# A change to a kernel

A Trainium2 kernel in raw Bass for eight cores. Each change is traced through the code before it is run; then its result is given, and at the end why.

## The inputs

From the reference program:

~~~python
D_MODEL = 1024
BATCH = 1
SEQ = 1024
DEPTH = 1
N_HEADS_A = 16
N_KV_A = 2
HEAD_DIM_A = 64
GROUP_A = N_HEADS_A // N_KV_A
CMP_BLOCK = 32
CMP_STRIDE = 16
CMP_HIDDEN = 128
SEL_BLOCK = 64
SEL_TOPK = 16
WINDOW = 512
Q_BLOCK = 128
N_HEADS_R = 4
KEY_DIM_R = 128
VAL_DIM_R = 256
RET_CHUNK = 128
D_FF = ((8 * D_MODEL + 767) // 768) * 256
ROPE_THETA = 10000.0
EPS = 1e-6
NEG = -1e30
BIG = 1e9
W_Q_A = N_HEADS_A * HEAD_DIM_A
W_KV_A = 3 * 2 * N_KV_A * HEAD_DIM_A
W_G_A = 3 * N_HEADS_A
W_Q_R = N_HEADS_R * KEY_DIM_R
W_K_R = N_HEADS_R * KEY_DIM_R
W_V_R = N_HEADS_R * VAL_DIM_R
W_G_R = N_HEADS_R * VAL_DIM_R
W_MERGE = 2 * D_MODEL
IN_WIDTHS = (W_Q_A, W_KV_A, W_G_A, W_Q_R, W_K_R, W_V_R, W_G_R, W_MERGE)
IN_SPLITS = tuple(int(v) for v in np.cumsum(IN_WIDTHS)[:-1])
N_IN = sum(IN_WIDTHS)
kernel_name = "nsa_retention_gated_hybrid_block"
_drawn_inputs = setup_inputs
def setup_inputs(seed: int = 0) -> dict:
    key = jax.random.key(seed)
    ks = jax.random.split(key, 20)
    f32 = jnp.float32
    L = DEPTH
    nrm = lambda k, shape, s: jax.random.normal(k, shape, f32) * s
    gain = lambda k: 1.0 + 0.1 * jax.random.normal(k, (L, D_MODEL), f32)
    cmp_in = CMP_BLOCK * HEAD_DIM_A
    return {
        "x": jax.random.normal(ks[0], (BATCH, SEQ, D_MODEL), f32),
        "g_pre_mix": gain(ks[1]),
        "w_in": nrm(ks[2], (L, D_MODEL, N_IN), D_MODEL ** -0.5),
        "cmp_pos_k": nrm(ks[3], (L, CMP_BLOCK, HEAD_DIM_A), 0.1),
        "cmp_w1_k": nrm(ks[4], (L, cmp_in, CMP_HIDDEN), cmp_in ** -0.5),
        "cmp_w2_k": nrm(ks[5], (L, CMP_HIDDEN, HEAD_DIM_A), CMP_HIDDEN ** -0.5),
        "cmp_pos_v": nrm(ks[6], (L, CMP_BLOCK, HEAD_DIM_A), 0.1),
        "cmp_w1_v": nrm(ks[7], (L, cmp_in, CMP_HIDDEN), cmp_in ** -0.5),
        "cmp_w2_v": nrm(ks[8], (L, CMP_HIDDEN, HEAD_DIM_A), CMP_HIDDEN ** -0.5),
        "w_branch_a": nrm(ks[9], (L, N_HEADS_A * HEAD_DIM_A, D_MODEL), (N_HEADS_A * HEAD_DIM_A) ** -0.5),
        "w_branch_b": nrm(ks[10], (L, N_HEADS_R * VAL_DIM_R, D_MODEL), (N_HEADS_R * VAL_DIM_R) ** -0.5),
        "w_out": nrm(ks[11], (L, D_MODEL, D_MODEL), D_MODEL ** -0.5),
        "g_post_mix": gain(ks[12]),
        "g_pre_ffn": gain(ks[13]),
        "w_ffn_gate": nrm(ks[14], (L, D_MODEL, D_FF), D_MODEL ** -0.5),
        "w_ffn_up": nrm(ks[15], (L, D_MODEL, D_FF), D_MODEL ** -0.5),
        "w_ffn_down": nrm(ks[16], (L, D_FF, D_MODEL), D_FF ** -0.5),
        "g_post_ffn": gain(ks[17]),
    }
def setup_inputs(seed=0):
    import zlib
    import numpy as np
    out = dict(_drawn_inputs(seed))
    spreads = {}
    factors = {'cmp_pos_k': 8.0}
    for name, (base, spread) in spreads.items():
        noise = np.random.default_rng([zlib.crc32(name.encode()), seed]).standard_normal(out[name].shape)
        drawn = base * np.exp(spread * noise) if base else spread * noise
        out[name] = __import__('jax').numpy.asarray(drawn.astype(out[name].dtype))
    for name, factor in factors.items():
        out[name] = (out[name] * factor).astype(out[name].dtype)
    return out
~~~

## The kernel

This version passes the check below. Parts that the changes do not touch are left out, as marked.

~~~python
from contextlib import ExitStack
import concourse.bass as bass
# ... lines 3 to 8 stand in the diff
P = 128
CORES = 8
S = 1024
D = 1024
KC = D // P
CH = S // P
OWN = CH - 1
WIN0 = OWN - 4
NWIN = CH - WIN0
HALF = 512
DH = 64
KV = 2
HEADS = 16
NCMP = 63
CPITCH = NCMP + 3
RH = 4
# ... lines 25 to 27 left out
EPS = 1e-6
# ... lines 29 to 32 left out
FILLERS = ("gate",) * 2 + ("merge",) * 4 + ("b",) * 2
N_FILL, FIRST_B = len(FILLERS), FILLERS.index("b")
# ... lines 35 to 52 left out
SLOT_USE = [SLOT[:b + 1].count(SLOT[b]) for b in range(NB)]
# ... lines 54 to 65 left out
def layer(nc, xt_d, x_d, w_d, const_d, rope_d, pad_d, gain_d, out_d):
    with ExitStack() as ctx:
        def sem(name):
            return ctx.enter_context(nc.semaphore(name))
        def tile(scope, name, shape, dt=F32):
            return scope.enter_context(nc.sbuf_tensor(name, [P, *shape], dt))
        def weight_slots(scope, name, n):
            place = ExitStack()
            raw = tile(place, f"w_raw_{name}", [n, BLOCK])
            place.close()
            return [(raw[:, i, :], lo[:, i, :], hi[:, i, :]) for lo in [tile(scope, f"w_lo_{name}", [n, BLOCK], FR)]
                    for hi in [tile(scope, f"w_hi_{name}", [n, BLOCK], FR)] for i in range(n)]
        slots = weight_slots(ctx, "ring", 4)
        const = tile(ctx, "const_table", [N_CONST])
# ... lines 80 to 86 stand in the diff
        ident = const[:, C_ID:C_ID + P]
        scb = ExitStack()
        G = tile(scb, "ret_state_pre", [KC, RH * P])
        xh1 = tile(scb, "x_T_hi_odd", [KC, P], FR)
        xl1 = tile(scb, "x_T_lo_odd", [KC, P], FR)
        sck = ExitStack()
        wsel, ysum = tile(sck, "sel_weight_T", [2, P]), tile(sck, "att_y_parts", [2 * P])
        sck.close()
        kodd = tile(scb, "ret_k_odd", [RH * P])
        vs = tile(scb, "sel_v_rows", [CH, P])
        scv = ExitStack()
        vcr = tile(scv, "cmp_v_rows", [CH, P])
# ... lines 99 to 119 left out
        mlog = tile(sc2, "merge_gates", [2 * D])
        pth = [tile(sc2, "probs_T_hi_even", [2, HALF], FR)]
# ... lines 122 to 134 left out
        qt = tile(sc2b, "q_rope_part", [HALF])
# ... lines 136 to 152 left out
        pth.append(tile(sc3, "probs_T_hi_odd", [2, HALF], FR))
        ptl = [tile(sc3, f"probs_T_lo_{i}", [2, HALF], FR) for i in ("even", "odd")]
# ... lines 155 to 166 left out
        glog = tile(scg, "ret_gate", [D])
# ... lines 168 to 202 left out
        block = ctx.enter_context(nc.Block())
# ... lines 204 to 226 left out
        def half_split_act(act, b, half):
            if half == 0:
                act.wait_ge(raw_loaded[SLOT[b]], 16 * SLOT_USE[b])
            at = slice(half * BLOCK // 2, (half + 1) * BLOCK // 2)
# ... lines 231 to 245 left out
        def half_split_pool(pool, b, half):
            if half == 0:
                wait_hi(pool, b)
            at = slice(half * BLOCK // 2, (half + 1) * BLOCK // 2)
# ... lines 250 to 266 left out
        def project_pe(pe, out, xh, xl, b, n, per, k0=0, k1=KC, wait=True, count=True):
            for k in range(k0, k1):
# ... lines 269 to 274 left out
                at = slice(r * n, (r + 1) * n)
                mm = matmul3(out, xh[:, k, :], xl[:, k, :], hi[:, at], lo[:, at], k == 0, k == KC - 1)
                if count and r == per - 1:
# ... lines 278 to 283 left out
        aq_scale = sem("att_query_scale")
# ... lines 285 to 294 left out
        def state_pe(pe, c):
            pe.wait_ge(kp_lo, c + 1)
            pe.wait_ge(xs_lo, c + 1)
            for f in range(KC):
# ... lines 299 to 301 left out
                at = slice(f * P, (f + 1) * P)
                matmul3(ps[:, 5 + i % 3, :], xsh[:, at], xsl[:, at], kph[:, c % 2, :], kpl[:, c % 2, :],
                        True, True).then_inc(g_done, 1)
        def first_chunks_pe(pe):
            for b, bank, done in ((B_KR, 3, kr_done), (B_KV, 0, kv_done)):
                for k0, k1 in ((0, 2), (2, 4), (4, KC)):
                    for c in range(2):
                        if b == B_KR and k0 != 2:
                            pe.wait_ge(x_lo, c + 1 if k0 == 0 else x_n(c))
                        mm = project_pe(pe, ps[:, bank + c, :], *x_of(c), b, HALF, 4, k0, k1, wait=c == 0, count=False)
                        if k1 == KC:
                            mm.then_inc(done, 1)
        def stage1_pe(pe):
            first_chunks_pe(pe)
            state_pe(pe, 0)
            for c in range(2, CH):
# ... lines 318 to 320 left out
                project_pe(pe, ps[:, c % 2, :], xh, xl, B_KV, HALF, 4, wait=False, count=False).then_inc(kv_done, 1)
                pe.wait_ge(kr_out, RH * (c - 1))
                project_pe(pe, ps[:, 3 + c % 2, :], xh, xl, B_KR, HALF, 4, wait=False, count=False).then_inc(kr_done, 1)
                if c >= WIN0:
                    if c > WIN0:
                        pe.wait_ge(kw_out, c - WIN0)
                    project_pe(pe, ps[:, 2, 0:2 * P], xh, xl, B_KW, 2 * P, 8, wait=c == WIN0, count=False)\
# ... lines 328 to 331 left out
        def x_part(c, first):
            return slice(0, KC // 2) if first else slice(KC // 2 if c < 2 else 0, KC)
        def x_hi_act(act, c, first=False):
# ... lines 335 to 346 left out
        def x_rms_act(act, c):
            act.wait_ge(x_ms, c + 1)
            nc.scalar.activation(rms[:, c:c + 1], ms[:, c:c + 1], ACT.Sqrt).then_inc(x_rms, 1)
# ... lines 350 to 358 left out
        def values_out_act(act, c):
            act.wait_ge(kv_done, c + 1)
            act.wait_ge(x_rstd, c + 1)
            for dst, at in ((vs, 2 * P), (vcr, 3 * P), (rows, 0)):
                w = 2 * P if dst is rows else P
                done = nc.scalar.activation(dst[:, c, :], ps[:, c % 2, at:at + w], ACT.Copy, scale=rstd[:, c:c + 1])
            done.then_inc(kv_out, 1)
        def keys_out_act(act, c):
# ... lines 367 to 370 left out
            for h in range(RH):
                at = slice(h * P, (h + 1) * P)
                nc.scalar.activation(key_rows(c)[:, at], ps[:, 3 + c % 2, at], ACT.Copy,
                                     scale=kscale[:, c, h:h + 1]).then_inc(kr_out, 1)
        def stage1_act(act):
# ... lines 376 to 398 left out
            for c in range(1, CH):
# ... lines 400 to 407 left out
                if c >= WIN0:
                    act.wait_ge(kw_done, c - WIN0 + 1)
                    nc.scalar.activation(wrows[:, :, c - WIN0, :], ps[:, 2, 0:2 * P].rearrange("p (a n) -> p a n", a=2), ACT.Copy,
                                         scale=rstd[:, c:c + 1]).then_inc(kw_out, 1)
# ... lines 412 to 416 left out
        def x_lo_dve(dve, c, first=False):
# ... lines 418 to 421 left out
        def x_mean_dve(dve, c):
            col = slice(c, c + 1)
            dve.wait_ge(x_sq, c + 1)
            nc.vector.tensor_scalar(ms[:, col], ss[:, col], 1.0 / D, EPS, ALU.mult, ALU.add).then_inc(x_ms, 1)
        def x_scale_dve(dve, c):
            col = slice(c, c + 1)
            dve.wait_ge(x_rms, c + 1)
            nc.vector.reciprocal(rstd[:, col], rms[:, col]).then_inc(x_rstd, 1)
            dve.wait_ge(x_rstd, c + 1)
            decay = const[:, C_DK + RH * c:C_DK + RH * (c + 1)]
            if c < OWN:
                nc.vector.tensor_scalar(kscale[:, c, :], decay, rstd[:, col], rstd[:, col], ALU.mult, ALU.mult)\
                    .then_inc(x_ks, 1)
            else:
                nc.vector.tensor_scalar(kscale[:, c, :], decay, rstd[:, col], None, ALU.mult).then_inc(x_ks, 1)
                nc.vector.tensor_scalar(aqscale[:], rstd[:, col], ATT_SCALE, None, ALU.mult).then_inc(aq_scale, 1)
        def state_dve(dve, c):
            for f in range(KC):
# ... lines 440 to 442 left out
                if c == 0:
                    nc.vector.tensor_scalar(G[:, f, :], ps[:, 5 + i % 3, :], g, None, ALU.mult).then_inc(g_added, 1)
                else:
                    dve.wait_ge(g_added, i - KC + 1)
                    nc.vector.scalar_tensor_tensor(out=G[:, f, :], in0=ps[:, 5 + i % 3, :], scalar=g, in1=G[:, f, :],
                                                   op0=ALU.mult, op1=ALU.add).then_inc(g_added, 1)
# ... lines 449 to 454 left out
        def stage1_dve(dve):
# ... lines 456 to 461 left out
            first_block(slice(0, BLOCK // 2), first_hi, first_lo)
            x_lo_dve(dve, 1, first=True)
            first_block(slice(BLOCK // 2, BLOCK), block_hi, block_lo)
# ... lines 465 to 487 left out
        def rope_pool(pool, x, part, table, heads, half, done):
# ... lines 489 to 491 left out
            def of(i):
                return table[:, i * half:(i + 1) * half].unsqueeze(1).to_broadcast([P, heads, half])
            tt(p4[:, :, 0, :], x4[:, :, 1, :], of(2), ALU.mult).then_inc(rope_step, 1)
            tt(p4[:, :, 1, :], x4[:, :, 0, :], of(1), ALU.mult).then_inc(rope_step, 1)
# ... lines 496 to 498 left out
            cos = table[:, 0:half].unsqueeze(1).to_broadcast([P, 2 * heads, half])
            tt(x3, x3, cos, ALU.mult).then_inc(rope_step, 1)
            steps[0] += 1
            pool.wait_ge(rope_step, steps[0])
            tt(x, x, part, ALU.add).then_inc(done, 1)
        def x_gain_pool(pool, c, first=False):
# ... lines 505 to 509 left out
            g = const[:, C_GT + k.start:C_GT + k.stop].unsqueeze(2).to_broadcast([P, k.stop - k.start, P])
            nc.gpsimd.tensor_tensor(xt[:, c % 2, k], xt[:, c % 2, k], g, ALU.mult).then_inc(x_gain, 1)
# ... lines 512 to 540 left out
        def stage1_sp(sp):
# ... lines 542 to 547 left out
            for c in range(2):
                at = slice(c * BLOCK // 2, (c + 1) * BLOCK // 2)
# ... lines 550 to 563 left out
                sp.wait_ge(xs_lo, c - 1)
                x_rows(c)
                if c == 2:
                    load_sp(sp, 4)
                    load_sp(sp, 5)
        qa_out, gate_out, qr_out = sem("q_out"), sem("gate_out"), sem("ret_q_out")
        q_roped, qr_roped = sem("q_roped"), sem("ret_q_roped")
        t_done, t_act, t_dve = sem("turned"), sem("turned_act"), sem("turned_dve")
        pads_set, c2_set = sem("pads_set"), sem("stage2_consts_set")
        gs_hi, gs_lo = sem("ret_pre_hi"), sem("ret_pre_lo")
        cmp_pos, cmp_hb, cmp_hid, cmp_kv, cmp_out, cmp_lo = (
            sem("cmp_positions"), sem("cmp_bias"), sem("cmp_hidden"), sem("cmp_kv"), sem("cmp_kv_out"), sem("cmp_k_lo"))
        cmp_up, keys_twice = [sem("cmp_in_k_lower"), sem("cmp_in_v_lower")], sem("keys_twice")
# ... lines 577 to 584 stand in the diff
            return 5 + i % 3
        def turn_pe(pe, i, sources):
            if i < 3:
                pe.wait_ge(g_added, KC * OWN)
            else:
                pe.wait_ge(t_act, i - 2)
                pe.wait_ge(t_dve, i - 2)
            for j, src in enumerate(sources):
                mm = nc.tensor.transpose(ps[:, t_bank(i), j * P:(j + 1) * P], src, ident)
            mm.then_inc(t_done, 1)
        def vr_bank(h):
            return (4, 3, 4, 4)[h]
        def values_pe(pe, h):
# ... lines 598 to 604 left out
            project_pe(pe, ps[:, vr_bank(h), 0:DV], XH, XL, B_VR + h, DV, 8, count=False)
# ... lines 606 to 623 left out
        def inner_pe(pe):
            pe.wait_ge(t_act, T_Q + 1)
            pe.wait_ge(t_dve, T_Q + 1)
            for h in range(RH):
                at = slice(h * P, (h + 1) * P)
                mm = nc.tensor.matmul(ps[:, INNER_BANK, at], kT[:, at], qdT[:, at], start=True, stop=True)
            mm.then_inc(in_done, 1)
        def retention_pe(pe, h):
            at = slice(h * P, (h + 1) * P)
# ... lines 633 to 648 left out
        def stage2_pe(pe):
# ... lines 650 to 653 left out
            for g in range(2):
                pe.wait_ge(kv_out, OWN + g)
                project_pe(pe, ps[:, g, :], XH, XL, B_QA + 2 * g, HALF, 4)
# ... lines 657 to 663 left out
            project_pe(pe, ps[:, 3, :], XH, XL, B_QR, HALF, 4)
# ... lines 665 to 699 left out
        def turned_keys(i):
            if i in (T_KS0, T_KS1):
                return kk, klo, slice((i == T_KS1) * HALF, ((i == T_KS1) + 1) * HALF), HALF
            return (kkw, klw, slice(0, HALF), HALF) if i == T_KW0 else (kkw, klw, slice(HALF, HALF + P), P)
        def turned_keys_act(act, i):
            hi, _, at, w = turned_keys(i)
            act.wait_ge(t_done, i + 1)
            for v in range(KV):
                half = slice(64 * v, 64 * v + 64)
                done = nc.scalar.activation(hi[half, v, at], ps[half, t_bank(i), 0:w], ACT.Copy)
            done.then_inc(t_act, 1)
        def turned_keys_dve(dve, i):
            hi, lo, at, w = turned_keys(i)
            dve.wait_ge(t_act, i + 1)
            for v in range(KV):
                half = slice(64 * v, 64 * v + 64)
# ... lines 716 to 724 left out
        def turned_cmp_act(act, i):
            act.wait_ge(t_done, i + 1)
            nc.scalar.activation(turned_cmp(i)[:, 0], by_offset(i, slice(0, 64)), ACT.Copy).then_inc(t_act, 1)
        def turned_cmp_dve(dve, i):
            dve.wait_ge(t_done, i + 1)
            nc.vector.tensor_copy(turned_cmp(i)[:, 1], by_offset(i, slice(64, 128))).then_inc(t_dve, 1)
# ... lines 731 to 739 left out
        def value_out_act(act, h):
# ... lines 741 to 743 left out
            nc.scalar.activation(vo[:, h % 2, :], ps[:, vr_bank(h), 0:DV], ACT.Copy, scale=rs_own).then_inc(vo_out, 1)
# ... lines 745 to 756 left out
        def stage2_act(act):
# ... lines 758 to 761 left out
            turned_cmp_act(act, T_VC0)
            act.wait_ge(multiplied, n_mult(B_QA + 1))
            act.wait_ge(aq_scale, 1)
            nc.scalar.activation(qrow[:, 0:HALF], ps[:, 0, :], ACT.Copy, scale=aqscale[:]).then_inc(qa_out, 1)
            split_act(act, B_QR)
            act.wait_ge(multiplied, n_mult(B_QA + 3))
            nc.scalar.activation(qrow[:, HALF:D], ps[:, 1, :], ACT.Copy, scale=aqscale[:]).then_inc(qa_out, 1)
            split_act(act, B_QR + 1)
            turned_keys_act(act, T_KS1)
            turned_cmp_act(act, T_KC1)
            turned_cmp_act(act, T_VC1)
            split_act(act, B_VR)
            act.wait_ge(multiplied, n_mult(B_GATE))
# ... lines 775 to 781 stand in the diff
            split_act(act, B_VR + 1)
            turned_keys_act(act, T_KW0)
            turned_keys_act(act, T_KW1)
            act.wait_ge(t_done, T_K + 1)
            nc.scalar.activation(kT[:, 0:256], ps[:, t_bank(T_K), 0:256], ACT.Copy).then_inc(t_act, 1)
            value_out_act(act, 0)
            state_split_act(act, 1)
            split_act(act, B_VR + 2)
            value_out_act(act, 1)
            state_split_act(act, 2)
            hidden_act(act, 0)
            act.wait_ge(t_done, T_Q + 1)
            nc.scalar.activation(qdT[:, 0:256], ps[:, t_bank(T_Q), 0:256], ACT.Copy).then_inc(t_act, 1)
# ... lines 795 to 801 left out
            nc.scalar.activation(gates[:], gates[:], ACT.Exp, scale=-1.0).then_inc(g_exp, 1)
# ... lines 803 to 838 left out
        def stats_dve(dve, h):
            dve.wait_ge(o_out, h + 1)
            nc.vector.bn_stats(bst[:, h, :], ret[:, h, :]).then_inc(bn, 1)
        def stage2_dve(dve):
            for b in range(B_QA + 1, B_GATE + 1):
                split_dve(dve, b)
            turned_keys_dve(dve, T_KS0)
            turned_cmp_dve(dve, T_KC0)
            turned_cmp_dve(dve, T_VC0)
            for t, x in enumerate((kcs, vcs)):
                pos = const[:, C_POS + 16 * t:C_POS + 16 * (t + 1)].rearrange("p (n r) -> p r n", n=2)
                for v in range(KV):
                    spare = x[0:64, v, :].rearrange("p (r e n) -> p r e n", e=2, n=CPITCH)[:, :, :, NCMP + 1:]
                    for e in range(2):
                        done = nc.vector.tensor_copy(spare[:, :, e, :], pos[64 * e:64 * e + 64])
                done.then_inc(cmp_pos, 1)
            split_dve(dve, B_QR)
# ... lines 856 to 861 stand in the diff
            turned_cmp_dve(dve, T_VC1)
            nc.vector.tensor_copy(maskr[:, 0:P], const[:, C_MASK + P:C_MASK + 2 * P]).then_inc(c2_set, 1)
            nc.vector.tensor_copy(maskr[:, P:2 * P], const[:, C_MASK:C_MASK + P]).then_inc(c2_set, 1)
            nc.vector.tensor_copy(maskr[:, 2 * P:], const[:, C_MASK + 2 * P:C_MASK + N_MASK]).then_inc(c2_set, 1)
            nc.vector.tensor_copy(identr[:], ident).then_inc(c2_set, 1)
            state_split_dve(dve, 0)
            split_dve(dve, B_VR + 1)
            turned_keys_dve(dve, T_KW0)
            turned_keys_dve(dve, T_KW1)
            dve.wait_ge(t_act, T_K + 1)
            nc.vector.tensor_copy(kT[:, 256:512], ps[:, t_bank(T_K), 256:512]).then_inc(t_dve, 1)
            state_out_dve(dve, 0)
# ... lines 874 to 883 left out
            nc.vector.tensor_tensor(im[:], ps[:, INNER_BANK, :], const[:, C_DEC:C_DEC + RH * P], ALU.mult).then_inc(im_out, 1)
# ... lines 885 to 897 left out
            nc.vector.tensor_scalar(gates[:], gates[:], 1.0, None, ALU.add).then_inc(g_one, 1)
            dve.wait_ge(g_one, 1)
            nc.vector.reciprocal(gates[:], gates[:]).then_inc(g_inv, 1)
            dve.wait_ge(g_inv, 1)
            nc.vector.tensor_scalar(gates[:, 0:48:3], gates[:, 0:48:3], const[:, C_VALID:C_VALID + 1], None, ALU.mult)\
                .then_inc(g_ok, 1)
            dve.wait_ge(g_ok, 1)
            dve.wait_ge(cmp_out, 2)
            dve.wait_ge(pads_set, 3)
            nc.vector.tensor_tensor(kcl[0:64, :, 0:NCMP], ps[0:64, CMP_BANK, 0:KV * NCMP].rearrange("p (v n) -> p v n", v=KV),
                                    kch[0:64, :, 0:NCMP].bitcast(F32), ALU.subtract).then_inc(cmp_lo, 1)
            nc.vector.tensor_tensor(vC[0:NCMP, :, DH:P], ps[0:NCMP, CMP_BANK, 256:256 + P].rearrange("p (v n) -> p v n", v=KV),
                                    vC[0:NCMP, :, 0:DH].bitcast(F32), ALU.subtract).then_inc(cmp_lo, 1)
            state_out_dve(dve, 3)
            max_dve(dve, 0, 0)
            max_dve(dve, 0, 1)
            weights_dve(dve, 0, 0)
            weights_dve(dve, 0, 1)
            max_dve(dve, 1, 0)
# ... lines 917 to 941 stand in the diff
            pool.wait_ge(qa_out, 1)
            rope_pool(pool, qrow[:, 0:HALF], qt[:], const[:, C_ROPEA:C_ROPEA + 96], 8, 32, q_roped)
            for t, (i, x) in enumerate(((T_KC1, kcs), (T_VC1, vcs))):
                pool.wait_ge(t_act, i + 1)
                pool.wait_ge(t_dve, i + 1)
                pool.wait_ge(cmp_pos, t + 1)
                pool.dma_start(x[64:128, :, 0:15 * CPITCH], x[0:64, :, CPITCH:16 * CPITCH]).then_inc(cmp_up[t], 16)
            pool.wait_ge(q_roped, 1)
            pool.wait_ge(qr_out, RH)
            rope_pool(pool, qrr[:], qt[:], const[:, C_ROPER:C_ROPER + 192], RH, 64, qr_roped)
            pool.wait_ge(qr_roped, 1)
            pool.wait_ge(qa_out, 2)
            pool.wait_ge(gs_lo, 2)
            rope_pool(pool, qrow[:, HALF:D], qt[:], const[:, C_ROPEA:C_ROPEA + 96], 8, 32, q_roped)
# ... lines 956 to 960 left out
            for v in range(KV):
                there, here = slice(64 * (1 - v), 64 * (1 - v) + 64), slice(64 * v, 64 * v + 64)
                for x in (kk, kkw):
                    w = S if x is kk else NWIN * P
                    pool.dma_start(x[there, v, 0:w], x[here, v, 0:w]).then_inc(keys_twice, 16)
            for n, (x, v) in enumerate(((vs[:], vS), (wrows[:, 1], vW))):
                x = x.rearrange("p c (v d) -> p c v d", v=KV)
                nc.gpsimd.tensor_copy(v[:, :, :, 0:DH], x).then_inc(v_hi, 1)
                pool.wait_ge(v_hi, n + 1)
                nc.gpsimd.tensor_tensor(v[:, :, :, DH:P], x, v[:, :, :, 0:DH].bitcast(F32), ALU.subtract).then_inc(v_lo, 1)
        tq_done, q_hi, q_lo, q_set = sem("q_turned"), sem("q_hi"), sem("q_lo"), sem("q_rows_set")
        att_s, att_nm, att_exp = sem("att_scores"), sem("att_neg_max"), sem("att_exp")
        att_c, att_w, att_p = sem("att_weight_steps"), sem("att_weights"), sem("att_probs_weighted")
        att_t, pt_hi, pt_lo = sem("att_turned"), sem("probs_T_hi"), sem("probs_T_lo")
        w_sel, y_sum = sem("sel_weight_T"), sem("att_y_parts")
# ... lines 976 to 982 stand in the diff
                  [("win", kb) for kb in range(4)], [("win", 4), ("cmp", 5)]]
        STEPS = 4 * HEADS
        O_BANK, F_BANK, T_BANK = 6, 7, 4
        def step(s):
            return 2 * (s // 8) + s % 2, s % 8 // 2
        def turned_by(p, part):
            return 8 * (p // 2) + 4 * part + 3 + p % 2
        def next_part(s):
            return 2 * (s // 8) + 2 + s % 8 // 4, s % 4 // 2
        FILL, FILL_STEPS = KC * N_FILL, STEPS - 3
        FILL_TO = []
        for s_ in range(STEPS):
            last_ = FILL_TO[-1] if s_ else KC
            taken_ = last_ % KC == 0 and s_ > 0 and (s_ == 1 or FILL_TO[-2] < last_ or
                                                     last_ // KC in (4, 5) and FILL_TO[-4] < last_)
            FILL_TO.append(last_ if taken_ or s_ == 0 else
                           min(round(KC + (FILL - KC) * (s_ + 1) / FILL_STEPS), (last_ // KC + 1) * KC, FILL))
        FILLED_AT = [-1] + [min(s_ for s_ in range(STEPS) if FILL_TO[s_] >= KC * (j + 1)) for j in range(1, N_FILL)]
# ... lines 1001 to 1006 stand in the diff
            kv = p * KV // HEADS
            qa, qb = q2[:, p, :], q1[:, p % 4, :]
            def keys(out, k_hi, k_lo, masks):
                nc.tensor.matmul(out, qa, k_hi, start=True, stop=False)
                for col, w, m in masks:
                    nc.tensor.matmul(out[:, col:col + w], identr[:], m, start=False, stop=False)
                return nc.tensor.matmul(out, qb, k_lo, start=False, stop=True)
            edge, diag, last = maskr[:, 0:P], maskr[:, P:2 * P], maskr[:, P:N_MASK]
            if part == 0:
                pe.wait_ge(q_set, max(p + 1, 4))
            if p >= 1:
                pe.wait_ge(att_exp, 3 * p - 2 if part == 0 else 3 * p)
            if part == 0:
                keys(ps[:, 0, :], kk[:, kv, 0:HALF], klo[:, kv, 0:HALF], [])
                keys(ps[:, 1, :], kk[:, kv, HALF:S], klo[:, kv, HALF:S], [(3 * P, P, diag)]).then_inc(att_s, 1)
            else:
                keys(ps[:, 2, :], kkw[:, kv, 0:HALF], klw[:, kv, 0:HALF], [(0, P, edge)])
                keys(ps[:, 3, 0:P + DH], kkw[:, kv, HALF:], klw[:, kv, HALF:], [(0, P + DH, last)]).then_inc(att_s, 1)
        def probs_pe(pe, s):
# ... lines 1026 to 1029 left out
            for j, (kind, kb) in enumerate(GROUPS[g]):
# ... lines 1031 to 1033 left out
            if g == 3:
                mm = nc.tensor.transpose(ps[:, T_BANK + s % 2, 2 * P:3 * P], rg[:, p % 4, 1:2].to_broadcast([P, P]), ident)
            mm.then_inc(att_t, 1)
        def pv_pe(pe, u):
# ... lines 1038 to 1042 left out
            for j, (kind, kb) in enumerate(GROUPS[g]):
                w = DH if kind == "cmp" else P
                v = {"sel": vS[:, kb % CH, kv, :], "win": vW[:, kb % NWIN, kv, :], "cmp": vC[0:DH, kv, :]}[kind]
                at = slice(2 * P, 4 * P) if kind == "sel" else slice(0, 2 * P)
# ... lines 1047 to 1052 left out
        def fill_pe(pe, m0, m1):
            for m in range(m0, m1):
                j, k = divmod(m, KC)
                if k == 0:
                    pe.wait_ge(*((fill_out, j) if j else (o_out, 2)))
                    if j in (4, 5):
                        pe.wait_ge(tr_lo, j - 3)
                if k % 4 == 0 and FILLERS[j] == "b":
                    pe.wait_ge(tr_lo, k // 4 + 1)
                hi, lo = turned[0] if FILLERS[j] == "b" else (XH, XL)
                project_pe(pe, ps[:, F_BANK, :], hi, lo, B_FILL + 2 * j, HALF, 4, k, k + 1)
# ... lines 1064 to 1105 left out
        def exp_act(act, p, part):
            def exp(kind, out, src):
                b = BR[kind]
                nc.scalar.activation(out, src, ACT.Exp, bias=nm[:, p % 2, b:b + 1],
                                     accum_out=ls[:, p % 2, b:b + 1]).then_inc(att_exp, 1)
            act.wait_ge(att_nm, 2 * p + part + 1)
            if p >= 3:
                act.wait_ge(att_t, turned_by(p - 3, part))
            if p >= 2:
                act.wait_ge(att_w, 3 * (p - 2) + (1 if part == 0 else 3))
            if part == 0:
                exp("sel", Ps[:, p % 3, :], two_banks(0))
            else:
                exp("win", Pw[:, p % 3, 0:NWIN * P], two_banks(2)[:, 0:NWIN * P])
# ... lines 1120 to 1131 stand in the diff
        def pair_sum_dve(dve, pair):
            dve.wait_ge(pv_done, 4 * pair + 4)
            dve.wait_ge(w_sel, 2 * pair + 2)
            nc.vector.tensor_tensor(ysum[:], ps[:, O_BANK, 2 * P:4 * P], wsel[:].rearrange("p a n -> p (a n)"), ALU.mult)\
                .then_inc(y_sum, 1)
            dve.wait_ge(y_sum, 2 * pair + 1)
            if pair >= 1:
                dve.wait_ge(y_T, pair)
            for a in range(2):
                here, at = slice(64 * a, 64 * a + 64), slice(a * P, (a + 1) * P)
                for part, out in ((a, ya), (1 - a, yb)):
                    half = slice(64 * part, 64 * part + 64)
                    done = nc.vector.tensor_tensor(out[here, :], ps[half, O_BANK, at], ysum[half, at], ALU.add)
            done.then_inc(y_sum, 1)
        def pair_add(engine, ops, pair):
# ... lines 1147 to 1150 left out
            ops.tensor_tensor(yT[:], ya[:], yb[:], ALU.add).then_inc(y_T, 1)
        def pair_lo(engine, ops, pair):
            engine.wait_ge(y_hi, pair + 1)
            hi, lo = turned[1]
            ops.tensor_tensor(lo[:, pair, :], yT[:], hi[:, pair, :].bitcast(F32), ALU.subtract).then_inc(att_y, 1)
        def stage3_act(act):
            for s in range(STEPS):
                for j in range(N_FILL):
                    if s - 1 == FILLED_AT[j]:
                        fill_act(act, j)
                probs_act(act, s)
                if s % 2 == 1 and s + 8 <= STEPS:
# ... lines 1163 to 1173 stand in the diff
                    if s - 1 == TURN_AT[i]:
                        rows_act(act, i)
                for b in SPLIT_AT:
                    if b not in DVE_HI and s in (SPLIT_AT[b] - 1, SPLIT_AT[b]):
                        half_split_act(act, b, s + 1 - SPLIT_AT[b])
            for j in range(N_FILL):
                if FILLED_AT[j] == STEPS - 1:
                    fill_act(act, j)
            act.wait_ge(fill_out, N_FILL)
            nc.scalar.activation(mlog[:], mlog[:], ACT.Sigmoid).then_inc(m_sig, 1)
        def max_dve(dve, p, part):
            i = p % 2
            dve.wait_ge(att_s, 2 * p + part + 1)
# ... lines 1187 to 1191 left out
        def weights_dve(dve, p, part):
            i = p % 2
            branches = (1,) if part == 0 else (2, 0)
            for n, b in enumerate(branches):
                dve.wait_ge(att_exp, 3 * p + 1 + part + n)
                nc.vector.reciprocal(li[:, i, b:b + 1], ls[:, i, b:b + 1]).then_inc(att_c, 1)
            if p >= 4:
                dve.wait_ge(att_t, turned_by(p - 4, 1))
            for n, b in enumerate(branches):
                dve.wait_ge(att_c, 3 * p + 1 + part + n)
                nc.vector.tensor_scalar(rg[:, p % 4, b:b + 1], li[:, i, b:b + 1], 1e30, gates[:, 3 * p + b:3 * p + b + 1],
                                        ALU.min, ALU.mult).then_inc(att_w, 1)
        def weigh_pool(pool, p):
            pool.wait_ge(att_w, 3 * p + 3)
            for kind, at in (("win", slice(0, NWIN * P)), ("cmp", slice(NWIN * P, NWIN * P + DH))):
                x = Pw[:, p % 3, at]
                w = rg[:, p % 4, BR[kind]:BR[kind] + 1].to_broadcast([P, at.stop - at.start])
                done = nc.gpsimd.tensor_tensor(x, x, w, ALU.mult)
            done.then_inc(att_p, 1)
        def stage3_pool(pool):
            pool.wait_ge(cmp_lo, 2)
            split_pool(pool, B_FILL + 1)
            for p in range(2):
                split_pool(pool, B_FILL + 2 + p)
                weigh_pool(pool, p)
            for s in range(STEPS):
                if s % 4 == 1 and s // 4 + 4 < HEADS:
                    query_pool(pool, s // 4 + 4)
                if s % 8 == 3 and s >= 8:
                    pair_add(pool, nc.gpsimd, s // 8 - 1)
                if s % 4 == 3 and s + 6 < STEPS:
                    weigh_pool(pool, next_part(s - 1)[0])
                if s % 8 == 6 and s >= 8:
                    pair_lo(pool, nc.gpsimd, s // 8 - 1)
                if s == NORM_AT + RH:
                    norm_pool(pool)
                for b in SPLIT_AT:
                    if s in (SPLIT_AT[b], SPLIT_AT[b] + 1):
# ... lines 1230 to 1235 stand in the diff
                if s % 2 == 0 and s + 8 < STEPS:
                    max_dve(dve, *next_part(s))
                for b in DVE_HI:
                    if s == SPLIT_AT[b] - 1:
                        hi_dve(dve, b)
                if s % 8 == 1 and s >= 8:
                    pair_sum_dve(dve, s // 8 - 1)
                for i in range(2):
                    if s - 1 == TURN_AT[i]:
                        rows_dve(dve, i)
                if s in range(2, 2 + RH):
# ... lines 1247 to 1252 stand in the diff
            pair_add(dve, nc.vector, HEADS // 2 - 1)
            pair_lo(dve, nc.vector, HEADS // 2 - 1)
        tr, tr_hi, tr_lo = sem("rows_turned"), sem("rows_T_hi"), sem("rows_T_lo")
        m_sig, b_out, a_out, mixed = sem("merge_sigmoid"), sem("branch_b_out"), sem("branch_a_out"), sem("mixed")
        o_sq, o_ms, o_rms, o_rs = sem("o_sq"), sem("o_ms"), sem("o_rms"), sem("o_rstd")
        o_gain, o_nrm, x_mid, h_row = sem("o_gained"), sem("o_normed"), sem("x_mid_done"), sem("h_rows")
        sqrt_ready, x_gained = sem("sqrt_ready"), sem("x_own_gained")
        h_sq, h_ms, h_rms, h_rs = sem("h_sq"), sem("h_ms"), sem("h_rms"), sem("h_rstd")
        f_silu, f_hid, f_t, f_hi, f_lo = sem("f_silu"), sem("f_hidden"), sem("f_turned"), sem("f_hi"), sem("f_lo")
        e_sq, e_ms, e_rms, e_rs = sem("e_sq"), sem("e_ms"), sem("e_rms"), sem("e_rstd")
        first_out, e_gain, e_y, stored = sem("first_half_out"), sem("e_gained"), sem("e_y"), sem("out_stored")
        ROW_BANKS = (F_BANK, F_BANK, 0, 1, 0, 1)
        def rows_pe(pe, i, src):
            if i >= 1:
# ... lines 1267 to 1271 left out
        def early_rows_pe(pe, i):
            pe.wait_ge(fill_out, 4 + i)
            pe.wait_ge(r_y, 1)
            rows_pe(pe, i, ret[:].rearrange("p h e -> p (h e)"))
        TURNED = {"mix": (0, 1), "h": (1, 3)}
        def turned_of(i):
            hi, lo = turned[1 if i >= 4 else 0]
            at = (slice(None), slice(4 * (i % 2), 4 * (i % 2) + 4), slice(None))
# ... lines 1280 to 1288 left out
        def rows_project_pe(pe, which, b, bank, half, k0=0, k1=4):
# ... lines 1290 to 1295 left out
            project_pe(pe, ps[:, bank, :], hi, lo, b - half, HALF, 4, 4 * half + k0, 4 * half + k1)
        def mix_whole_pe(pe, b, bank):
            pe.wait_ge(tr_hi, 3)
            pe.wait_ge(raw_loaded[SLOT[b]], 16 * SLOT_USE[b])
            for k in range(4):
                mm = nc.tensor.matmul(ps[:, bank, :], mixT[:, k, :], raw_of(b)[:, k * HALF:(k + 1) * HALF],
# ... lines 1302 to 1307 left out
        def ffn_down_pe(pe, j):
# ... lines 1309 to 1314 left out
            for n in range(2):
                for t in range(2):
                    at = slice(t * D + n * HALF, t * D + (n + 1) * HALF)
# ... lines 1318 to 1366 left out
        def sqrt_ready_act(act):
            nc.scalar.activation(tot[:, 15:16], const[:, C_VALID:C_VALID + 1], ACT.Sqrt).then_inc(sqrt_ready, 1)
# ... lines 1369 to 1372 left out
        def stage4_act(act):
# ... lines 1374 to 1383 left out
            for g in range(2):
                act.wait_ge(multiplied, n_mult(B_WO + 2 + g))
                sq_act(act, ps[:, 6 + g, :], g, junk4[:, g * HALF:(g + 1) * HALF], o_sq)
# ... lines 1387 to 1395 left out
            nc.scalar.activation(tot[:, 8:9], tot[:, 7:8], ACT.Sqrt).then_inc(h_rms, 1)
            split_act(act, B_FFN + 5)
            for j in range(FCH):
# ... lines 1399 to 1404 left out
                nc.scalar.activation(sg[:, j % 2, :], ps[:, gate_up_bank(j), 0:256], ACT.Silu, scale=tot[:, 9:10]).then_inc(f_silu, 1)
# ... lines 1406 to 1411 left out
            for g in range(2):
                act.wait_ge(*((first_out, 1) if g == 0 else (multiplied, n_mult(DOWN[-1]))))
                sq_act(act, ps[:, 6 + g, :], 10 + g, h2[:, g * HALF:(g + 1) * HALF], e_sq)
            root_act(act, 10, e_sq, e_ms, e_rms)
        def root_act(act, c, sq, m, r):
            act.wait_ge(m, 1)
            act.wait_ge(sq, 2)
            nc.scalar.activation(tot[:, c + 4:c + 5], tot[:, c + 1:c + 2], ACT.Sqrt, bias=tot[:, c + 3:c + 4], scale=1.0 / D)\
# ... lines 1420 to 1429 left out
        def half_mean_dve(dve, c, sq, m):
            dve.wait_ge(sq, 1)
            nc.vector.tensor_scalar(tot[:, c + 3:c + 4], tot[:, c:c + 1], 1.0 / D, EPS, ALU.mult, ALU.add).then_inc(m, 1)
        def rows_rstd_dve(dve, c, r, rs):
            dve.wait_ge(r, 1)
            nc.vector.reciprocal(tot[:, c + 5:c + 6], tot[:, c + 4:c + 5]).then_inc(rs, 1)
            dve.wait_ge(rs, 1)
        def stage4_dve(dve):
# ... lines 1438 to 1441 left out
            def half(g):
                return slice(g * HALF, (g + 1) * HALF)
            splits(range(ATT_SPLITS.stop, B_WO))
            dve.wait_ge(m_sig, 1)
            for g in range(2):
                dve.wait_ge(multiplied, n_mult(B_WA + 2 + g))
                nc.vector.tensor_tensor(ps[:, 4 + g, :], ps[:, 4 + g, :], mlog[:, half(g)], ALU.mult).then_inc(a_out, 1)
                dve.wait_ge(a_out, g + 1)
                dve.wait_ge(b_out, 1)
                nc.vector.tensor_tensor(mix[:, half(g)], ps[:, 4 + g, :], tb[:, half(g)], ALU.add).then_inc(mixed, 1)
# ... lines 1452 to 1456 left out
            nc.vector.tensor_tensor(ps[:, 4, :], ps[:, 6, :], gain[:, 1, half(0)], ALU.mult).then_inc(o_gain, 1)
            rows_rstd_dve(dve, 0, o_rms, o_rs)
            dve.wait_ge(o_gain, 1)
            nc.vector.scalar_tensor_tensor(out=h2[:, half(0)], in0=ps[:, 4, :], scalar=tot[:, 5:6],
                                           in1=xg[:, half(0)], op0=ALU.mult, op1=ALU.add).then_inc(h_row, 1)
            nc.vector.scalar_tensor_tensor(out=ps[:, 5, :], in0=ps[:, 7, :], scalar=tot[:, 5:6],
                                           in1=gain[:, 1, half(1)], op0=ALU.mult, op1=ALU.mult).then_inc(o_nrm, 1)
            rows_dve(dve, 4)
            dve.wait_ge(o_nrm, 1)
            nc.vector.tensor_tensor(h2[:, half(1)], ps[:, 5, :], xg[:, half(1)], ALU.add).then_inc(h_row, 1)
            splits((B_FFN + 1, B_FFN + 2))
            for g in range(2):
                nc.vector.scalar_tensor_tensor(out=x2[:, half(g)], in0=ps[:, 6 + g, :], scalar=tot[:, 5:6],
                                               in1=gain[:, 0, half(g)], op0=ALU.mult, op1=ALU.mult).then_inc(o_nrm, 1)
            for g in range(2):
                dve.wait_ge(o_nrm, g + 2)
                nc.vector.tensor_tensor(x2[:, half(g)], x2[:, half(g)], xown[:, half(g)], ALU.add).then_inc(x_mid, 1)
# ... lines 1474 to 1476 left out
            nc.vector.tensor_scalar(tot[:, 7:8], tot[:, 6:7], 1.0 / D, EPS, ALU.mult, ALU.add).then_inc(h_ms, 1)
            dve.wait_ge(h_rms, 1)
            nc.vector.reciprocal(tot[:, 9:10], tot[:, 8:9]).then_inc(h_rs, 1)
            splits(range(B_FFN + 4, B_FFN + 6))
            dve.wait_ge(h_rs, 1)
            for j in range(FCH):
# ... lines 1483 to 1486 left out
                nc.vector.scalar_tensor_tensor(out=hd[:, j % 2, :], in0=ps[:, gate_up_bank(j), 256:512], scalar=tot[:, 9:10],
                                               in1=sg[:, j % 2, :], op0=ALU.mult, op1=ALU.mult).then_inc(f_hid, 1)
# ... lines 1489 to 1493 left out
            for g in range(2):
# ... lines 1495 to 1498 left out
                nc.vector.tensor_tensor(y[:, half(g)], ps[:, 6 + g, :], gain[:, 2, half(g)], ALU.mult).then_inc(e_gain, 1)
            rows_rstd_dve(dve, 10, e_rms, e_rs)
            for g in range(2):
                dve.wait_ge(e_gain, g + 1)
                nc.vector.scalar_tensor_tensor(out=y[:, half(g)], in0=y[:, half(g)], scalar=tot[:, 15:16],
                                               in1=x2[:, half(g)], op0=ALU.mult, op1=ALU.add).then_inc(e_y, 1)
        def stage4_pool(pool):
            pool.wait_ge(m_sig, 1)
            pool.wait_ge(pv_done, PV_GROUPS)
            nc.gpsimd.tensor_tensor(tb[:], ret[:].rearrange("p h e -> p (h e)"), mlog[:, D:2 * D], ALU.mult).then_inc(b_out, 1)
# ... lines 1509 to 1512 left out
            nc.gpsimd.tensor_tensor(xg[:], xown[:], gain[:, 1, :], ALU.mult).then_inc(x_gained, 1)
            pool.wait_ge(x_gained, 1)
            pool.wait_ge(mid_loaded, 16)
            nc.gpsimd.tensor_tensor(gain[:, 1, :], gain[:, 1, :], gain[:, 0, :], ALU.mult).then_inc(x_gained, 1)
            pool.dma_start(gain[:, 2, :], gain_d[:, 2, :]).then_inc(end_loaded, 16)
        @block.sync
        def _(sp):
# ... lines 1520 to 1528 left out
            for g in range(2):
                sp.wait_ge(e_y, g + 1)
                sp.dma_start(out_d[:, g * HALF:(g + 1) * HALF], y[:, g * HALF:(g + 1) * HALF]).then_inc(stored, 16)
# ... lines 1532 to 1556 left out
def kernel(**inputs):
# ... lines 1558 to 1570 left out
    def halves(w):
        return blocks_of(w[:, 0:HALF], 4) + blocks_of(w[:, HALF:2 * HALF], 4)
# ... lines 1573 to 1585 left out
    gate, up = a["w_ffn_gate"][0], a["w_ffn_up"][0]
    down = blocks_of(a["w_ffn_down"][0], 2)
    gate_up = []
    for j in range(FCH):
        at = slice(256 * j, 256 * (j + 1))
        gate_up.append(blocks_of(np.concatenate([gate[:, at], up[:, at]], 1), 4))
# ... lines 1592 to 1600 left out
        half = d // 2
# ... lines 1602 to 1624 left out
        first = (OWN - core) * P
# ... lines 1626 to 1652 left out
~~~

## The check

Each version is built for the chip and then run in the instruction-level simulator with its race detector on. The run must end, and the outputs must be finite and agree with the reference within bounds. A version can fail by a data race, a semaphore race, a deadlock, NaN or inf, wrong values, a read of memory that it has not written, or a refusal by the build. The simulator fills memory that was never written with NaN and refuses most reads of bytes that still belong to an earlier tile.

## Change 1, to the kernel above

~~~diff
--- before.py
+++ after.py
@@ -3,6 +3,7 @@
 from concourse import mybir
 F32 = mybir.dt.float32
 FR = mybir.dt.float32r
+I32 = mybir.dt.int32
 ALU = mybir.AluOpType
 ACT = mybir.ActivationFunctionType
 AX = mybir.AxisListType
@@ -80,7 +81,7 @@
         ss, ms, rms, rstd = (tile(ctx, n, [CH]) for n in ("sum_sq", "mean_sq", "rms", "rstd"))
         kscale = tile(ctx, "key_scale", [CH, RH])
         qscale = tile(ctx, "query_scale", [RH])
-        aqscale = tile(ctx, "att_query_scale", [1])
+        aqscale, half_rs = tile(ctx, "att_query_scale", [1]), tile(ctx, "half_rstd", [1])
         tot = tile(ctx, "row_stats", [16])
         bst, mv, lnv = tile(ctx, "ret_bn", [RH, 6]), tile(ctx, "ret_mean_var", [RH, 2]), tile(ctx, "ret_ln", [3, RH])
         ps = ctx.enter_context(nc.psum_tensor("ps", [P, 8, HALF], F32))
@@ -577,8 +578,8 @@
         vo_out, R_out = sem("ret_v_out"), sem("ret_state_out")
         q_scale = sem("ret_q_scale")
         in_done, im_out, o_done, o_out = sem("ret_inner_done"), sem("ret_inner_out"), sem("ret_o_done"), sem("ret_o_out")
-        bn, agg, ln_ve, ln_std, ln_rs, ret_ln = (
-            sem("ret_bn"), sem("ret_agg"), sem("ret_var"), sem("ret_std"), sem("ret_rstd"), sem("ret_normed"))
+        bn, agg, ln_rs, ln_fold, ret_ln = (
+            sem("ret_bn"), sem("ret_agg"), sem("ret_rstd_steps"), sem("ret_rstd_folded"), sem("ret_normed"))
         rs_own = rstd[:, OWN:OWN + 1]
         T_KS0, T_KC0, T_VC0, T_KS1, T_KC1, T_VC1, T_KW0, T_KW1, T_K, T_Q = range(10)
         def t_bank(i):
@@ -775,7 +776,7 @@
             nc.scalar.activation(gates[:], ps[:, 2, 0:48], ACT.Copy, scale=rs_own).then_inc(gate_out, 1)
             state_split_act(act, 0)
             act.wait_ge(multiplied, n_mult(B_QR + 1))
-            act.wait_ge(q_scale, 1)
+            act.wait_ge(q_scale, 2)
             for h in range(RH):
                 at = slice(h * P, (h + 1) * P)
                 nc.scalar.activation(qrr[:, at], ps[:, 3, at], ACT.Copy, scale=qscale[:, h:h + 1]).then_inc(qr_out, 1)
@@ -856,6 +857,7 @@
             split_dve(dve, B_QR + 1)
             turned_keys_dve(dve, T_KS1)
             dve.wait_ge(kr_roped, CH)
+            nc.vector.tensor_scalar(half_rs[:], rs_own, 0.5, None, ALU.mult).then_inc(q_scale, 1)
             nc.vector.tensor_scalar(qscale[:], const[:, C_DQ:C_DQ + RH], rs_own, None, ALU.mult).then_inc(q_scale, 1)
             split_dve(dve, B_VR)
             turned_cmp_dve(dve, T_KC1)
@@ -917,25 +919,41 @@
             max_dve(dve, 1, 1)
             weights_dve(dve, 1, 0)
             weights_dve(dve, 1, 1)
+        ROOT = ps[:, 3, 3 * P:3 * P + 3 * RH]
+        v_, t_, r_ = (ROOT[:, i * RH:(i + 1) * RH] for i in range(3))
         def norm_stats_dve(dve):
             dve.wait_ge(bn, RH)
             for h in range(RH):
                 nc.vector.bn_aggr(mv[:, h, :], bst[:, h, :]).then_inc(agg, 1)
             dve.wait_ge(agg, RH)
-            nc.vector.tensor_scalar(lnv[:, 0, :], mv[:, :, 1], EPS, None, ALU.add).then_inc(ln_ve, 1)
+            nc.vector.tensor_scalar(v_, mv[:, :, 1], EPS, None, ALU.add).then_inc(ln_rs, 1)
+            dve.wait_ge(ln_rs, 1)
+            nc.vector.tensor_scalar(t_.bitcast(I32), v_.bitcast(I32), 1, None, ALU.arith_shift_right).then_inc(ln_rs, 1)
+            dve.wait_ge(ln_rs, 2)
+            nc.vector.tensor_scalar(r_.bitcast(I32), t_.bitcast(I32), -1.0, float(0x5f3759df), ALU.mult, ALU.add)\
+                .then_inc(ln_rs, 1)
+        def newton_dve(dve, i):
+            dve.wait_ge(ln_rs, 3 + 4 * i)
+            nc.vector.tensor_tensor(t_, r_, r_, ALU.mult).then_inc(ln_rs, 1)
+            dve.wait_ge(ln_rs, 4 + 4 * i)
+            nc.vector.tensor_tensor(t_, t_, v_, ALU.mult).then_inc(ln_rs, 1)
+            dve.wait_ge(ln_rs, 5 + 4 * i)
+            nc.vector.tensor_scalar(t_, t_, -0.5, 1.5, ALU.mult, ALU.add).then_inc(ln_rs, 1)
+            dve.wait_ge(ln_rs, 6 + 4 * i)
+            nc.vector.tensor_tensor(r_, r_, t_, ALU.mult).then_inc(ln_rs, 1)
         def norm_dve(dve):
-            dve.wait_ge(ln_std, 1)
-            nc.vector.reciprocal(lnv[:, 2, :], lnv[:, 1, :]).then_inc(ln_rs, 1)
-            dve.wait_ge(ln_rs, 1)
+            dve.wait_ge(ln_rs, 3 + 4 * NEWTON)
+            nc.vector.tensor_scalar(lnv[:, 2, :], r_, half_rs[:], None, ALU.mult).then_inc(ln_fold, 1)
+            dve.wait_ge(ln_fold, 1)
             nc.vector.scalar_tensor_tensor(out=lnv[:, 0, :], in0=mv[:, :, 0], scalar=-1.0, in1=lnv[:, 2, :],
-                                           op0=ALU.mult, op1=ALU.mult).then_inc(ln_rs, 1)
+                                           op0=ALU.mult, op1=ALU.mult).then_inc(ln_fold, 1)
         def norm_act(act, h):
-            act.wait_ge(ln_rs, 2)
+            act.wait_ge(ln_fold, 2)
             nc.scalar.activation(ret[:, h, :], ret[:, h, :], ACT.Identity, bias=lnv[:, 0, h:h + 1],
                                  scale=lnv[:, 2, h:h + 1]).then_inc(ret_ln, 1)
         def norm_pool(pool):
             pool.wait_ge(ret_ln, RH)
-            pool.wait_ge(r_silu, 1)
+            pool.wait_ge(fill_out, 2)
             flat = ret[:].rearrange("p h e -> p (h e)")
             nc.gpsimd.tensor_tensor(flat, flat, glog[:], ALU.mult).then_inc(r_y, 1)
         def stage2_pool(pool):
@@ -976,7 +994,7 @@
         y_T, y_hi, att_y = sem("att_y_T"), sem("att_y_T_hi"), sem("att_y_T_lo")
         v_hi, v_lo = sem("v_hi"), sem("v_lo")
         g_exp, g_one, g_inv, g_ok = sem("gate_exp"), sem("gate_one"), sem("gate_sigmoid"), sem("gate_valid")
-        fill_out, r_silu, r_y = sem("fill_out"), sem("ret_silu"), sem("ret_y_done")
+        fill_out, g_tanh, r_y = sem("fill_out"), sem("ret_gate_tanh"), sem("ret_y_done")
         q_zero, q_one = sem("q_zeros_set"), sem("q_ones_set")
         BR = {"cmp": 0, "sel": 1, "win": 2}
         GROUPS = [[("sel", kb) for kb in range(4)], [("sel", kb) for kb in range(4, 8)],
@@ -1001,6 +1019,7 @@
         BLOCK_AT = [-1, -1] + [min(s_ for s_ in range(STEPS) if FILL_TO[s_] >= 4 * (i + 1)) for i in range(2, 2 * N_FILL)]
         SPLIT_AT = {b: BLOCK_AT[b - 4 - B_FILL] + 4 + (b == B_FILL + 5) for b in ATT_SPLITS}
         assert max(SPLIT_AT.values()) + 1 < STEPS
+        NEWTON = 3
         NORM_AT, TURN_AT = FILLED_AT[1] + 1, (FILLED_AT[3] + 1, FILLED_AT[4] + 1)
         assert FILL_TO[-1] == FILL and TURN_AT[-1] < STEPS
         def scores_pe(pe, p, part):
@@ -1120,12 +1139,20 @@
                 exp("cmp", Pw[:, p % 3, NWIN * P:NWIN * P + DH], ps[:, 3, P:P + DH])
         def fill_act(act, j):
             act.wait_ge(multiplied, n_mult(B_FILL + 2 * j + 1))
+            if FILLERS[j] == "gate":
+                nc.scalar.activation(glog[:, j * HALF:(j + 1) * HALF], ps[:, F_BANK, :], ACT.Tanh, scale=half_rs[:]).then_inc(g_tanh, 1)
+                return
             if FILLERS[j] == "b":
                 dst, scale = ret[:].rearrange("p h e -> p (h e)"), 1.0
             else:
-                dst, scale = (glog if FILLERS[j] == "gate" else mlog)[:], rs_own
+                dst, scale = mlog[:], rs_own
             at = j - FILLERS.index(FILLERS[j])
             nc.scalar.activation(dst[:, at * HALF:(at + 1) * HALF], ps[:, F_BANK, :], ACT.Copy, scale=scale).then_inc(fill_out, 1)
+        def gate_dve(dve, j):
+            at = slice(j * HALF, (j + 1) * HALF)
+            dve.wait_ge(g_tanh, j + 1)
+            nc.vector.scalar_tensor_tensor(out=glog[:, at], in0=glog[:, at], scalar=1.0, in1=ps[:, F_BANK, :],
+                                           op0=ALU.add, op1=ALU.mult).then_inc(fill_out, 1)
         def pair_hi_act(act, pair):
             act.wait_ge(y_T, pair + 1)
             nc.scalar.activation(turned[1][0][:, pair, :], yT[:], ACT.Copy).then_inc(y_hi, 1)
@@ -1163,11 +1190,6 @@
                     exp_act(act, *next_part(s - 1))
                 if s % 8 == 5 and s >= 8:
                     pair_hi_act(act, s // 8 - 1)
-                if s == NORM_AT:
-                    act.wait_ge(ln_ve, 1)
-                    nc.scalar.activation(lnv[:, 1, :], lnv[:, 0, :], ACT.Sqrt).then_inc(ln_std, 1)
-                    act.wait_ge(fill_out, 2)
-                    nc.scalar.activation(glog[:], glog[:], ACT.Silu).then_inc(r_silu, 1)
                 if s in range(NORM_AT + 2, NORM_AT + 2 + RH):
                     norm_act(act, s - NORM_AT - 2)
                 for i in range(2):
@@ -1230,6 +1252,9 @@
                         half_split_pool(pool, b, s - SPLIT_AT[b])
         def stage3_dve(dve):
             for s in range(STEPS):
+                for j in range(FILLERS.count("gate")):
+                    if s - 1 == FILLED_AT[j]:
+                        gate_dve(dve, j)
                 if s % 2 == 1 and s >= 3 and s - 2 + 8 <= STEPS:
                     weights_dve(dve, *next_part(s - 3))
                 probs_dve(dve, s)
@@ -1247,6 +1272,8 @@
                     stats_dve(dve, s - 2)
                 if s == 2 + RH:
                     norm_stats_dve(dve)
+                if s in range(3 + RH, 3 + RH + NEWTON):
+                    newton_dve(dve, s - 3 - RH)
                 if s == NORM_AT + 1:
                     norm_dve(dve)
             pair_sum_dve(dve, HEADS // 2 - 1)
~~~

### Trace

1. The hunks, in diff order.
 - `I32` is a new dtype name.
 - `half_rs` is a new SBUF tile, [P, 1], 4 bytes per partition.
 - Semaphores `ln_ve` and `ln_std` go; `ln_rs` stays and `ln_fold` is new.
 - The ACT wait before the retention queries becomes `q_scale` 2, and DVE writes `half_rs` with an increment of `q_scale`.
 - `ROOT` is PSUM bank 3, columns 384 to 395, cut into `v_`, `t_`, `r_` of 4 columns each. Square root and reciprocal become a shift, an integer guess and `newton_dve`.
 - `norm_dve` folds `half_rs` in; `norm_act` waits on `ln_fold` 2; `norm_pool` waits on `fill_out` 2.
 - `r_silu` becomes `g_tanh`; `NEWTON = 3`.
 - `fill_act` writes tanh for gate blocks, and `gate_dve` finishes them and increments `fill_out`.
 - `stage3_act` loses its Sqrt and Silu; `stage3_dve` gains the calls.

2. Who writes `half_rs` before its first read? DVE writes it after `dve.wait_ge(kr_roped, CH)` and increments `q_scale` to 1; `qscale` follows and takes it to 2. ACT waits `q_scale` 2 in stage 2, earlier on its own queue than any `fill_act`. Waiting for 2 covers both writes. `rs_own` was read at the same place before. DVE's later read in `norm_dve` as a pointer scalar comes after many DVE waits reached through ACT. This closes.

3. Is the gate algebra right? silu(z) = (z/2)(1 + tanh(z/2)), with z = raw·rs. `glog` now holds (tanh + 1)·raw. The missing factor rs/2 is `half_rs`. `lnv[:, 2, :]` is r·`half_rs`, and the bias is −mean times that same row, so the factor reaches the whole normalised value. The product in `norm_pool` equals the old one.

4. `fill_out` now has increments from two engines; is a wait ambiguous? Blocks 0 and 1 are gates, so DVE gives 1 and 2. PE block 2 begins with `pe.wait_ge(fill_out, 2)`, and ACT's increment 3 needs `multiplied` from that block. The values come in a chain. `norm_pool`'s 2 can only be met by both gate increments. Inside `F_BANK`, ACT reads, then `gate_dve` waits `g_tanh` j+1, then PE waits `fill_out`; the bank passes from one engine to the next in order.

5. Trips of the schedule. `FILL_TO[0] = 8`, and s = 1 is taken, giving 8. At s = 2, round(8 + 56·3/61) = 11; at s = 7, 15; at s = 8, 16. So `FILLED_AT[1] = 8` and `NORM_AT = 9`. `gate_dve(0)` runs at s = 0 and `gate_dve(1)` at s = 9; ACT's fills are at the same steps, ahead of its other work in that step. `norm_stats_dve` is at s = 6, Newton at s = 7, 8, 9, and `norm_dve` at s = 10. `ln_rs` goes 3, then 7, 11, 15, and `norm_dve` waits 3 + 4·3 = 15. `norm_act` starts at s = 11. These counts agree, and no cycle appears in them.

6. Is the guess numerically sound? The shift works on raw bits. The multiply and add run in fp32, so about 1.6e9 is rounded by at most some tens of units in the integer, a relative error near 1e-5. Three Newton steps from a roughly 3 percent guess leave fp32 accuracy. The outputs are 4-byte dtypes, which PSUM accepts.

7. Are the Newton operands legal? `nc.vector.tensor_tensor(t_, r_, r_, ALU.mult)` has both tensor inputs in PSUM, as do `t_, v_` and `r_, t_`. The Trainium skill's PSUM page allows one PSUM tensor input per VectorE instruction; with two, the second is read as zeros with no error raised. On the chip t becomes 0, the factor becomes 1.5, and r·0 gives r = 0, so the normalised rows vanish. Whether the build refuses it is not shown in the printed lines. This is a real fault whatever reports it.

8. Are bank 3's columns 384 to 395 free? `scores_pe` part 1 writes `ps[:, 3, 0:P + DH]`, columns 0 to 191. `exp("win")` reads 640 columns from bank 2 on, so columns 0 to 127 of bank 3, and `exp("cmp")` reads 128 to 191. No bytes overlap. A matmul with start set clears the bank's written bits, not its data, so `v_` survives.

9. Is the bank itself guarded? The PSUM page says that two engines on one bank and quadrant collide even at disjoint columns, so it must be ordered by bank. At s = 6, next_part(6) = (3, 1). DVE runs `max_dve(3, 1)` first, waiting `att_s` 8, and then `norm_stats_dve`, which writes `v_`, `t_`, `r_` in bank 3 on all partitions. ACT at s = 7 runs `exp_act(3, 1)`, whose wait is `att_nm` 2·3 + 1 + 1 = 8. That value concerns the maxima, not the root steps after them. Its other waits are `att_t` `turned_by(0, 1)` = 7 and `att_w` 3·1 + 3 = 6, both about earlier pairs. Nothing makes ACT's read of bank 3 follow the `v_` write.

10. Could a DVE wait order the other direction? `weights_dve(3, 0)` at s = 7 waits `att_exp` 10, which covers only the sel exponent of pair 3. `weights_dve(3, 1)`, which waits up to 12, runs at s = 9. So the s = 6 root steps and the Newton steps at s = 7 and 8 have no wait on the win and cmp reads of bank 3.

11. PE against DVE. `scores_pe(4, 1)` waits `q_set` for pair 4 in part 0 and `att_exp` 3·4 = 12, then writes bank 3. The Newton operations at s = 8 and 9 and `norm_dve`'s read of `r_` at s = 10 have no semaphore that PE waits on. `max_dve(4, 1)` at s = 10 precedes `norm_dve` and waits for the write to finish, but ACT's exponent of (4, 1) can then overlap `norm_dve`. Of the root steps' own semaphores, only `ln_fold` goes to another engine, to `norm_act` at s = 11. The bank is shared by three engines without an order.

12. Weighing. The gate rewrite and the counts are sound. Bank 3 is touched by DVE with no edge to ACT's exponent reads or PE's score writes, an unordered PSUM bank conflict in the printed code on every build. The double PSUM inputs would give wrong values, or a refusal if the builder has such a rule, which no line shows. The forecast is a race report on bank 3, with the operand fault as the main alternative.

Verdict before the run: it fails with a data race (chance of passing: 4 in 100).

### Result

The version was refused by the build.

~~~text
AssertionError: tensor_tensor: in0 and in1 cannot both be in PSUM; an instruction reads at most one non-scalar input from PSUM (copy one to SBUF first)
  line 1578, in layer: @block.vector
  line 1582, in _: stage3_dve(dve)
  line 1276, in stage3_dve: newton_dve(dve, s - 3 - RH)
  line 937, in newton_dve: nc.vector.tensor_tensor(t_, r_, r_, ALU.mult).then_inc(ln_rs, 1)
~~~

## Trying a fix

Step 7 found this: `newton_dve` hands `tensor_tensor` `r_` as both in0 and in1, and `ROOT` puts both in `ps` bank 3. SBUF rows cure this and step 9's bank sharing. `lnv` has three rows of `RH`, and its row 1 lost its use when the Sqrt went.

~~~diff
--- before.py
+++ after.py
@@ -920,6 +920,5 @@
             weights_dve(dve, 1, 0)
             weights_dve(dve, 1, 1)
-        ROOT = ps[:, 3, 3 * P:3 * P + 3 * RH]
-        v_, t_, r_ = (ROOT[:, i * RH:(i + 1) * RH] for i in range(3))
+        v_, t_, r_ = (lnv[:, i, :] for i in range(3))
         def norm_stats_dve(dve):
             dve.wait_ge(bn, RH)
~~~

All three Newton products now read SBUF, and bank 3 is left to PE, ACT and the maxima. No space is added. `norm_dve` scales row 2 in place after `ln_rs` 15, then overwrites row 0, whose last Newton read that count covers; `norm_act` waits for `ln_fold` 2. The builder already took the integer guess at s = 6, before the message. What remains is how the simulator rounds it, and the new `gate_dve` waits against left-out PE lines. Chance of passing: 82 in 100.

The patched version passed the check.

The pass confirms that the operand fault is gone; the patched version was not run on a chip. The patch cures the fault: the root values leave PSUM, every Newton step and wait stays, and bank 3's sharing with them ends too. It gives up only their place in PSUM. No run tested the bank conflict or the gate hunks alone. The message names the first Newton product; the other two had the same form, and no other printed VectorE instruction has it.

## Why change 1 failed

The rule is the Trainium skill's limit in its PSUM page: a VectorE instruction takes at most one tensor input from PSUM, and the builder enforces it. One slice given twice counts as two inputs. Before the change, the root values were in `lnv` in SBUF, and a Sqrt and a `reciprocal`, each with one tensor input, did the work that the shift, the integer guess and the Newton steps now do.

On a chip. The build refuses this version, so no program exists and nothing reaches a chip.

The trace in hindsight. Step 7 found the exact line and rule, then left its effect open: "Whether the build refuses it is not shown in the printed lines." Step 12 went wrong by ranking bank 3 first. It called the conflict present "on every build", although a simulator race needs a program that has already been built. An operand form that a skill page rules out, with build refusal listed among the outcomes, should have stood above a race.

The second fault, in steps 9 to 11, was never run. `exp_act(3, 1)` waits for `att_nm` 8, `att_t` 7 and `att_w` 6, none of which covers the later root operations, so the suspicion is supported by the printed lines. The bodies of `probs_act` and `probs_dve`, which run earlier in each step, are partly or wholly left out, so the flat "Nothing" of step 9 and the claim of step 10 about s = 8 go further than those lines. The patched version cannot show whether the detector would have reported it, since its root values are in `lnv`.

Step 11 claimed too much in saying that no semaphore reaches PE after the Newton steps at s = 8: `gate_dve(1)` follows them at s = 9 and increments `fill_out`, which `fill_pe` waits on. The other arithmetic recounts correctly, including `NORM_AT = 9` and `ln_rs` 15.

To carry over. When scratch values move from SBUF to PSUM, count the PSUM tensor inputs of every VectorE instruction that reads them, including one slice used twice, and rank an illegal operand form above a race that needs a built program.
